# A change to a kernel

A Trainium2 kernel in Tile. Each change is traced through the code before it is run; then its result is given, and at the end why.

## The inputs

From the reference program:

~~~python
D_MODEL = 1024
BATCH = 1
SEQ = 256
DEPTH = 2
GRID_W = 64
CTX_LEN = 256
HEAD_DIM = 64
ATTN_WIDTH = D_MODEL // 2
RET_WIDTH = D_MODEL // 4
POOL_WIDTH = D_MODEL // 4
ATTN_Q_HEADS = ATTN_WIDTH // HEAD_DIM
ATTN_KV_HEADS = 2
ATTN_GROUP = ATTN_Q_HEADS // ATTN_KV_HEADS
KV_WIDTH = ATTN_KV_HEADS * HEAD_DIM
RET_HEADS = RET_WIDTH // HEAD_DIM
POOL_WINDOWS = (2, 4, 8, 16)
POOL_GROUP = POOL_WIDTH // len(POOL_WINDOWS)
MIX_WIDTH = ATTN_WIDTH + RET_WIDTH + POOL_WIDTH
IN_WIDTH = ATTN_WIDTH + 2 * KV_WIDTH + 4 * RET_WIDTH + POOL_WIDTH
Q_BLOCK = 128
RET_CHUNK = 128
ROPE_THETA = 10000.0
D_FF = ((8 * D_MODEL // 3 + 127) // 128) * 128
N_EXPERTS = 8
TOP_K = 2
N_DENSE = (DEPTH + 1) // 2
N_MOE = DEPTH // 2
NORM_EPS = 1e-6
kernel_name = 'hybrid_attn_retention_pool_moe_dit'
_drawn_inputs = setup_inputs
def setup_inputs(seed: int = 0) -> dict:
    key = jax.random.key(seed)
    ks = jax.random.split(key, 26)
    nrm = lambda k, shape, s: jax.random.normal(k, shape, jnp.float32) * s
    base_gamma = 1.0 - 2.0 ** (-5.0 - jnp.arange(RET_HEADS, dtype=jnp.float32))
    base_logit = jnp.log(base_gamma) - jnp.log1p(-base_gamma)
    return {
        'x': nrm(ks[0], (BATCH, SEQ, D_MODEL), 1.0),
        'c': nrm(ks[1], (BATCH, D_MODEL), 1.0),
        'ctx': nrm(ks[2], (BATCH, CTX_LEN, D_MODEL), 1.0),
        'c_ctx': nrm(ks[3], (D_MODEL,), 1.0),
        'w_mod': nrm(ks[4], (DEPTH, D_MODEL, 6 * D_MODEL), 0.5 * D_MODEL ** -0.5),
        'b_mod': nrm(ks[5], (DEPTH, 6 * D_MODEL), 0.02),
        'norm_pre_mix': 1.0 + nrm(ks[6], (DEPTH, D_MODEL), 0.05),
        'norm_post_mix': 1.0 + nrm(ks[7], (DEPTH, D_MODEL), 0.05),
        'norm_pre_ffn': 1.0 + nrm(ks[8], (DEPTH, D_MODEL), 0.05),
        'norm_post_ffn': 1.0 + nrm(ks[9], (DEPTH, D_MODEL), 0.05),
        'w_in': nrm(ks[10], (DEPTH, D_MODEL, IN_WIDTH), D_MODEL ** -0.5),
        'w_out': nrm(ks[11], (DEPTH, MIX_WIDTH, D_MODEL), MIX_WIDTH ** -0.5),
        'q_norm': 1.0 + nrm(ks[12], (DEPTH, HEAD_DIM), 0.05),
        'k_norm': 1.0 + nrm(ks[13], (DEPTH, HEAD_DIM), 0.05),
        'ret_decay_logit': jnp.broadcast_to(base_logit, (DEPTH, 2, RET_HEADS)) + nrm(ks[14], (DEPTH, 2, RET_HEADS), 0.1),
        'pool_w': nrm(ks[15], (DEPTH, len(POOL_WINDOWS), POOL_GROUP, POOL_GROUP), POOL_GROUP ** -0.5),
        'pool_scale': 1.0 + nrm(ks[16], (DEPTH, POOL_WIDTH), 0.05),
        'ffn_w1': nrm(ks[17], (N_DENSE, D_MODEL, D_FF), D_MODEL ** -0.5),
        'ffn_w3': nrm(ks[18], (N_DENSE, D_MODEL, D_FF), D_MODEL ** -0.5),
        'ffn_w2': nrm(ks[19], (N_DENSE, D_FF, D_MODEL), D_FF ** -0.5),
        'moe_router': nrm(ks[20], (N_MOE, D_MODEL, N_EXPERTS), D_MODEL ** -0.5),
        'moe_w1': nrm(ks[21], (N_MOE, N_EXPERTS, D_MODEL, D_FF), D_MODEL ** -0.5),
        'moe_w3': nrm(ks[22], (N_MOE, N_EXPERTS, D_MODEL, D_FF), D_MODEL ** -0.5),
        'moe_w2': nrm(ks[23], (N_MOE, N_EXPERTS, D_FF, D_MODEL), D_FF ** -0.5),
    }
def setup_inputs(seed=0):
    import zlib
    import numpy as np
    out = dict(_drawn_inputs(seed))
    spreads = {}
    factors = {'q_norm': 7.82, 'k_norm': 8.0}
    for name, (base, spread) in spreads.items():
        noise = np.random.default_rng([zlib.crc32(name.encode()), seed]).standard_normal(out[name].shape)
        drawn = base * np.exp(spread * noise) if base else spread * noise
        out[name] = __import__('jax').numpy.asarray(drawn.astype(out[name].dtype))
    for name, factor in factors.items():
        out[name] = (out[name] * factor).astype(out[name].dtype)
    return out
~~~

## The kernel

This version passes the check below. Parts that the changes do not touch are left out, as marked.

~~~python
import math
from contextlib import ExitStack
from itertools import chain
import numpy as np
import concourse.bass as bass
import concourse.tile as tile
from concourse import mybir
F32 = mybir.dt.float32
F32R = mybir.dt.float32r
I32 = mybir.dt.int32
AF = mybir.ActivationFunctionType
OP = mybir.AluOpType
DVE, ACT, PE = mybir.EngineType.DVE, mybir.EngineType.Activation, mybir.EngineType.PE
AX = mybir.AxisListType
PSUM = bass.MemoryType.PSUM
DRAM = bass.MemoryType.DRAM
D = 1024
KB = 8
SEQ = 256
FF = 2816
FB = 22
NE = 8
EPS = 1e-6
WINDOWS = (2, 4, 8, 16)
SLOTS = (128, 160, 128, 128, 128, 64, 64, 64)
RUNS = ((0,), (2,), (3,), (4,), (7,), (1, 6), (5,))
SCRATCH = 4096
RING2, RING3 = 3, 6
MA = 3
NFILL, SPL, FILLS = 2, 4, (1, 1)
SPIN0, SPIN1, SPIN2 = 15, 5, 2
LENT = {11: "few64"}
C_ID, C_TRI, C_IOTA, C_I8, C_CAP, C_COS, C_SIN, C_END = np.cumsum([0, 128, 128, 256, 8, 8, 128, 128]).tolist()
def shape_constants():
    c = np.zeros((128, C_END), np.float32)
    c[:, C_ID:C_ID + 128] = np.eye(128)
    c[:, C_TRI:C_TRI + 128] = np.triu(np.ones((128, 128)), 1)
    c[:, C_IOTA:C_IOTA + 256] = np.arange(256)
    c[:, C_I8:C_I8 + 8] = np.arange(8)
    c[:, C_CAP:C_CAP + 8] = SLOTS
    n = 16
    inv = (np.float32(10000.0) ** (-np.arange(n, dtype=np.float32) / n)).astype(np.float32)
    t = np.arange(SEQ)
    pos = np.stack([t // 64, t % 64], 1).astype(np.float32)
    ang = (pos[:, :, None] * inv).astype(np.float32).astype(np.float64)
    cos = np.stack([np.cos(ang), np.cos(ang)], 2).reshape(2, 128, 64)
    sin = np.stack([-np.sin(ang), np.sin(ang)], 2).reshape(2, 128, 64)
    for i in range(2):
        c[:, C_COS + 64 * i:C_COS + 64 * i + 64] = cos[i]
        c[:, C_SIN + 64 * i:C_SIN + 64 * i + 64] = sin[i]
    dist = (np.arange(384)[None, :] - 128 - np.arange(128)[:, None]).astype(np.float32)
    pool = np.zeros((4, SEQ, SEQ))
    for g, w in enumerate(WINDOWS):
        lo = np.clip(t - w // 2, 0, SEQ)
        hi = np.clip(t + w // 2, 0, SEQ)
        m = t[:, None]
        pool[g] = ((m >= lo) & (m < hi)) / (hi - lo) - (m == t)
    pool = pool.reshape(4, 2, 128, SEQ).transpose(2, 1, 0, 3).reshape(128, 2 * 4 * SEQ)
    return c, dist, np.ascontiguousarray(pool.astype(np.float32))
def finish(steps):
    for _ in steps:
        pass
def weave(main, side, ratio):
    due = 0.0
    for _ in main:
        due += ratio
        while due >= 1:
            due -= 1
            next(side, None)
class Net:
    def __init__(self, tc, I, out, dbg=None):
        self.tc, self.nc, self.I, self.out, self.dbg = tc, tc.nc, I, out, dbg or {}
    def dump(self, name, ap):
        if name in self.dbg:
            self.nc.gpsimd.dma_start(self.dbg[name], ap)
    def latest(self, *engines):
        done = self.nc.cur_bb.bb.instructions
        return [next(i for i in reversed(done) if i.engine == e) for e in engines]
    def behind(self, instructions):
        es = ExitStack()
        for i in instructions:
            es.enter_context(self.tc.issue_after(i))
        return es
    def mm(self):
        return self.ps.tile([128, 512], F32, name="mm", tag="mm", bufs=4)
    def at(self):
        return self.ps.tile([128, 512], F32, name="at", tag="at", bufs=self.nat)
    def md(self):
        return self.ps.tile([128, 512], F32, name="md", tag="md", bufs=1)
    def four(self):
        return [self.at(), self.at(), self.at(), self.md()]
    def s4(self, shape, name, dt=F32):
        return self.tmp.tile(shape, dt, name=name, tag="s4", bufs=5)
    def s2(self, shape, name, dt=F32):
        return self.tmp.tile(shape, dt, name=name, tag="s2", bufs=5)
    def junk(self):
        return self.tmp.tile([128, D], F32, name="junk", tag="junk", bufs=1)
    def features(self):
        return [self.tmp.tile([128, KB, 512], F32R, name=i, tag=i, bufs=1) for i in ("hh", "hl")]
    def rsqrt(self, y, x, pool, scale=1.0):
        v = self.nc.vector
        w = x.shape[-1]
        t = pool.tile([128, w], F32, name="rsq_t", tag="rsq_t", bufs=4)
        q = pool.tile([128, w], F32, name="rsq_q", tag="rsq_q", bufs=4)
        v.tensor_scalar(y.bitcast(I32), x.bitcast(I32), -0.5, float(0x5F3759DF), op0=OP.mult, op1=OP.add)
        v.tensor_mul(t, y, y)
        v.scalar_tensor_tensor(t, t, -3 / 16 * scale, x, op0=OP.mult, op1=OP.mult)
        v.scalar_tensor_tensor(y, t, 9 / 16 * scale, y, op0=OP.add, op1=OP.mult)
        v.tensor_mul(t, y, y)
        v.scalar_tensor_tensor(t, t, 64 / 9 / scale ** 2, x, op0=OP.mult, op1=OP.mult)
        v.scalar_tensor_tensor(q, t, -10 / 3, t, op0=OP.add, op1=OP.mult)
        v.scalar_tensor_tensor(y, q, 5.0, y, op0=OP.add, op1=OP.mult)
    def split(self, hi, lo, x):
        self.nc.scalar.activation(hi, x, AF.Copy)
        self.nc.vector.tensor_sub(lo, x, hi.bitcast(F32))
    def wload(self, src, a, n):
        tag = self.lent.pop(0) if self.lent else None
        if tag:
            t = self.work.tile([128, 2048], F32, name="w", tag=tag, bufs=MA if tag == "acts" else 1)
        else:
            r = self.rings[self.turn % len(self.rings)]
            self.turn += 1
            t = r.tile([128, 2048], F32, name="w", tag="w")
        self.nc.sync.dma_start(t, src)
        return t.rearrange("p (a n) -> p a n", a=a)
    def wsplit(self, x, place=None):
        a, n = x.shape[1], x.shape[2]
        if place is None:
            self.hturn += 1
            p = self.hls[self.hturn % len(self.hls)]
            place = [p.tile([128, 1024], F32R, name=i, tag=i) for i in ("wh", "wl")]
        h, l = place
        hv = h.rearrange("p (a n) -> p a n", a=a)
        lv = l.rearrange("p (a n) -> p a n", a=a)
        self.split(hv, lv, x)
        return hv, lv
    def block(self, src, n, k):
        return self.wload(src[k * n // 2048], 2048 // n, n)
    def units(self, src, n, back=False, pace=0, ahead=None, place=lambda k: None, order=None):
        a = 2048 // n
        for k in order or range(0, KB, a):
            w = ahead or self.block(src, n, k)
            ahead = None
            js = list(range(0, a, a // 2))
            if back and k + a == KB:
                js.reverse()
            for j in js:
                yield k + j, a // 2, self.wsplit(w[:, j:j + a // 2], place(k + j))
            self.fill(pace)
    def product(self, units, outs, op, tail):
        units = iter(units)
        total = KB
        done, held = 0, []
        first = True
        for k0, nk, w in units:
            if len(held) == 0 and total - done > tail * nk:
                for k in range(nk):
                    for t in outs:
                        op(outs[t], t, k0 + k, w[0][:, k], w[1][:, k], first, False)
                    first = False
                yield
# ... lines 162 to 164 left out
        n = sum(h[1] for h in held)
        for t in outs:
            i = 0
            for k0, nk, w in held:
                for k in range(nk):
                    i += 1
                    op(outs[t], t, k0 + k, w[0][:, k], w[1][:, k], first and i == 1, i == n)
            yield
    def mm3(self, out, a, b, start, stop):
        mm = self.nc.tensor.matmul
        mm(out, lhsT=a[0], rhs=b[0], start=start, stop=False)
        mm(out, lhsT=a[0], rhs=b[1], start=False, stop=False)
        mm(out, lhsT=a[1], rhs=b[0], start=False, stop=stop)
    def spin(self, p, n, w):
        for _ in range(n):
            self.nc.tensor.matmul(p[:, :w], lhsT=self.ident, rhs=self.cst[:, :w], start=True, stop=True)
    def setup(self):
        nc, tc, I = self.nc, self.tc, self.I
        k = self.const
        def con(shape, name, dt=F32):
            return k.tile(shape, dt, name=name)
        tmp_ = tc.tile_pool(name="tmp", bufs=1, reuse_waits="tile")
        tmp = tmp_.__enter__()
        cvec = tmp.tile([16, 128], F32, name="cvec")
# ... lines 189 to 195 left out
        rows = tmp.tile([52, 128], F32, name="rows")
# ... lines 197 to 207 left out
        cs = tmp.tile([16, 128], F32, name="cs")
# ... lines 209 to 231 left out
        self.gscr = self.scr.tile([2, 2, 2, D], F32, name="gscr")
    def decays(self):
        nc, I = self.nc, self.I
        con = lambda shape, name: self.const.tile(shape, F32, name=name)
# ... lines 236 to 238 left out
        na, u, s, s2, r_ = (tmp.tile([128, 16], F32, name=f"dec{i}", bufs=1) for i in range(5))
# ... lines 240 to 257 left out
    def source(self, i):
        src = self.I["x"] if i < 2 else self.I["ctx"]
        return src[(i % 2) * 128:(i % 2) * 128 + 128]
    def mod_group(self, l, g, ms=(), split=0):
        nc, I = self.nc, self.I
        tile_ = lambda name: self.tmp.tile([128, 512], F32, name=name, tag="mod", bufs=2)
# ... lines 264 to 307 left out
        def col(i, j0):
            dst = self.modc[l][i]
            nc.vector.tensor_copy(dst.rearrange("p m (j f) -> p f j m", j=2), tv[:, :, j0:j0 + 2, 0:2])
        def scale(i, gain):
            s = self.modc[l][i]
            f = self.fcol[:, gain:gain + 8]
            for m in range(2):
                nc.vector.scalar_tensor_tensor(s[:, m], s[:, m], 1.0, f, op0=OP.add, op1=OP.mult)
# ... lines 316 to 330 left out
    def fill(self, n=1):
        for _ in range(n):
            next(self.filler, None)
    def gate_tile(self, l, g, m):
        t = self.s4([128, D], "gate")
        s = self.gscr[l, g, m]
        self.nc.gpsimd.dma_start(t, bass.AP(tensor=s.tensor, offset=s.offset, ap=[[0, 128], [1, D]]))
        return t
    def rstd(self, src, junk, n=D):
        nc = self.nc
        w = len(src)
        ss = self.small.tile([128, w, 2], F32, name="ss", tag="ss", bufs=6)
        for i, pieces in enumerate(src):
            for j, x in enumerate(pieces):
                nc.scalar.activation(junk[i][:, :x.shape[-1]], x, AF.Square, accum_out=ss[:, i, j:j + 1])
        return self.scale(ss if len(src[0]) == 2 else ss[:, :, 0:1], n)
    def scale(self, ss, n, r=None):
        nc = self.nc
        w = ss.shape[1]
        ms = self.small.tile([128, w], F32, name="ms", tag="ms", bufs=6)
        if ss.shape[2] == 2:
            nc.vector.scalar_tensor_tensor(ms, ss[:, :, 0], n * EPS, ss[:, :, 1], op0=OP.add, op1=OP.add)
        else:
            nc.vector.tensor_scalar(ms, ss[:, :, 0], n * EPS, None, op0=OP.add)
        if r is None:
            r = self.small.tile([128, w], F32, name="rstd", tag="rstd", bufs=6)
        self.rsqrt(r, ms, self.small, n ** 0.5)
        return r
    def begin(self, xin, hh, hl, wq):
        nc, v = self.nc, self.nc.vector
        A, B = self.modc[0][:2]
# ... lines 362 to 367 left out
        for q in range(4):
# ... lines 369 to 390 left out
            for b, t in enumerate(tr):
# ... lines 392 to 396 left out
                for m in range(2):
# ... lines 398 to 400 left out
                    else:
                        v.tensor_scalar(h[:, c], t[:, c], A[:, m, k:k + 1], B[:, m, k:k + 1], op0=OP.mult, op1=OP.add)
                self.split(hh[:, k], hl[:, k], h)
            yield
    def table_tiles(self):
        T = lambda name, *shape: self.tmp.tile([128, *shape], F32, name=name)
        return ([T(f"gain{l}", 2, 64) for l in range(2)],
                [T(f"rope{l}", 2, 2, 2, 64) for l in range(2)],
                [T(name, 384) for name in ("dist", "rf", "rb")])
    def tables(self):
        nc, v, I = self.nc, self.nc.vector, self.I
# ... lines 412 to 423 left out
        for gain, rope in zip(self.gain, self.rope):
            v.tensor_scalar(gain[:, 0], gain[:, 0], 0.125, None, op0=OP.mult)
            for i in range(2):
                for t in range(2):
# ... lines 428 to 430 left out
                    for h in range(2):
                        v.tensor_mul(r5[:, :, h], sinv[:, t, :, h], g5[:, :, 1 - h])
        v.tensor_scalar(rf, dist, 0.0, None, op0=OP.max)
        v.tensor_scalar(rb, dist, -1.0, 0.0, op0=OP.mult, op1=OP.max)
    def prenorm(self, l, which, m, hh, hl):
        nc = self.nc
        A, B = self.modc[l][which], self.modc[l][which + 1]
# ... lines 438 to 443 left out
        for k0 in range(0, KB, 2):
# ... lines 445 to 451 left out
            for k in range(2):
# ... lines 453 to 455 left out
                else:
                    nc.vector.tensor_scalar(h[:, k], p[:, 256 * k:256 * k + 256], a, b, op0=OP.mult, op1=OP.add)
            self.split(hh[:, k0:k0 + 2, c], hl[:, k0:k0 + 2, c], h)
    def postnorm(self, l, which, tiles, src, g):
        nc = self.nc
# ... lines 461 to 472 left out
    def mixer(self, l, pool, xin=None):
        nc, I = self.nc, self.I
        v = nc.vector
        need = l == 0
        QT = (0, 1, 2, 3) if need else (0, 1)
        QN = 128 * len(QT)
        rate = 2 if need else 1
        hh, hl = self.features() if need else self.fh
        s4, s2 = self.s4, self.s2
        sl = lambda shape, name, dt=F32: pool.tile(shape, dt, name=name, tag="sl", bufs=4)
# ... lines 483 to 486 left out
        ahead = self.tc.tile_pool(name=f"early{l}", bufs=1, side="right", reuse_waits="tile")
        early = ahead.__enter__()
        def tok(cols, n, tiles, evac, ahead=None, tail=1):
            out = {t: self.mm() for t in tiles}
            def op(o, t, k, wh, wl, start, stop):
                s = slice(t * 128, t * 128 + 128)
                self.mm3(o[:, :n], (hh[:, k, s], hl[:, k, s]), (wh, wl), start, stop)
            yield from self.product(self.units(I["w_in"][l, cols // 256:(cols + n) // 256], n, pace=rate * 512 // n, ahead=ahead), out, op, tail)
            for t in tiles:
                evac(t, out[t])
        qk = {}
        def ev_q(t, p):
            if t not in qk:
                qk[t] = sl([128, 10, 64], "qk")
            nc.scalar.activation(qk[t][:, 0:8].rearrange("p h d -> p (h d)"), p, AF.Copy)
        vt = pool.tile([128, 4, 128], F32, name="vt")
        def ev_kv(t, p):
            if t not in qk:
                qk[t] = sl([128, 10, 64], "qk")
            nc.scalar.activation(qk[t][:, 8:10].rearrange("p h d -> p (h d)"), p[:, 0:128], AF.Copy)
            nc.scalar.activation(vt[:, t], p[:, 128:256], AF.Copy)
        qT = early.tile([128, 8, QN], F32R, name="qT")
        kT = early.tile([128, 2, 2, 512], F32R, name="kT")
        def prep(t):
# ... lines 511 to 515 left out
            ss = self.small.tile([128, 10], F32, name="qss", tag="qss")
            v.tensor_reduce(ss[:, :nh], sq[:, :nh], axis=AX.X, op=OP.add)
            v.tensor_scalar(ss[:, :nh], ss[:, :nh], 1.0 / 64, EPS, op0=OP.mult, op1=OP.add)
            r = self.small.tile([128, 10], F32, name="qr", tag="qr")
# ... lines 520 to 560 left out
        if xin is not None:
            more, self.filler = self.filler, iter(())
            ready = self.begin(xin, hh, hl, I["w_in"][l, 0:2])
            next(ready)
            load_tables = self.tables()
# ... lines 566 to 576 left out
        else:
            proj = tok(512, 256, (2, 3, 0, 1), ev_kv, self.ahead, KB)
            next(proj)
            next(proj)
            self.prenorm(l, 0, 0, hh, hl)
            finish(chain(proj, tok(0, 512, QT, ev_q)))
        self.dump(f"qT{l}", qT.bitcast(F32))
        self.dump(f"kT{l}", kT.bitcast(F32))
        mha, mla = (pool.tile([128, 4, QN], F32R, name=f"mixa{i}") for i in range(2))
        def attend():
# ... lines 587 to 589 left out
            for pr in range(4):
                kv = pr // 2
                pT = {}
                for h in (2 * pr, 2 * pr + 1):
# ... lines 594 to 596 left out
                    for t in QT:
# ... lines 598 to 603 left out
                        mx = self.small.tile([128, 1], F32, name="mx", tag="mx", bufs=4)
                        v.tensor_reduce(mx, sp[:, :n], axis=AX.X, op=OP.max, negate=True)
                        sm = self.small.tile([128, 1], F32, name="sm", tag="sm", bufs=4)
                        pe = s2([128, 512], "pe")
# ... lines 608 to 629 left out
        def project_qk():
            out = {b: self.mm() for b in range(4)}
            def op_qk(o, b, k, wh, wl, start, stop):
                n = QN if b < 2 else 512
                s = slice(b * 128, b * 128 + 128)
                self.mm3(o[:, :n], (wh[:, s], wl[:, s]), (hh[:, k, :n], hl[:, k, :n]), start, stop)
            yield from self.product(self.units(I["w_in"][l, 3:5], 512, pace=rate), out, op_qk, 1)
            qq, kk = self.features()
# ... lines 638 to 653 left out
        rv = sl([128, 4, 256], "rv")
        sg = sl([128, len(QT), 256], "sg")
        pp = sl([128, len(QT), 256], "pp")
        def ev_gp(t, p):
            nc.scalar.activation(sg[:, t], p[:, 0:256], AF.Copy)
            v.tensor_copy(pp[:, t], p[:, 256:512])
        def values():
            yield from tok(1280, 256, (0, 1, 2, 3), lambda t, p: nc.scalar.activation(rv[:, t], p[:, :256], AF.Copy))
            r3 = rv.rearrange("p t (h d) -> p (t h) d", d=64)
            mu = self.small.tile([128, 16], F32, name="mu", tag="mu", bufs=1)
            v.tensor_reduce(mu, r3, axis=AX.X, op=OP.add)
            v.tensor_scalar(mu, mu, 1.0 / 64, None, op0=OP.mult)
            v.tensor_tensor(r3, r3, mu[:, :, None].to_broadcast([128, 16, 64]), op=OP.subtract)
        def pool_tokens():
            band, ys = [], []
            for m in range(2):
                t = pool.tile([128, 4, 256], F32, name="band", tag="band", bufs=2)
                nc.sync.dma_start(t, I["band"][:, m * 1024:(m + 1) * 1024].rearrange("p (g t) -> p g t", g=4))
                band.append(t)
            wp = pool.tile([128, 2, 128], F32, name="wp")
# ... lines 674 to 695 left out
            mp.extend(pool.tile([128, 2, QN], F32R, name="mp", tag="band", bufs=2) for _ in range(2))
# ... lines 697 to 705 left out
        if need:
            res = self.es.enter_context(self.tc.tile_pool(name="res", bufs=1, side="right", reuse_waits="tile"))
            self.res_t = [res.tile([128, D], F32, name=f"res{i}") for i in range(2)]
            self.ctx_pool = self.tc.tile_pool(name="resc", bufs=1, side="right", reuse_waits="tile")
            res = self.ctx_pool.__enter__()
            self.res_t += [res.tile([128, D], F32, name=f"res{i}") for i in (2, 3)]
            for i in range(4):
                nc.gpsimd.dma_start(self.res_t[i], self.source(i))
        else:
            self.ctx_pool.__exit__(None, None, None)
            more = self.es.enter_context(self.tc.tile_pool(name="ring2", bufs=RING2, side="right", reuse_waits="tile"))
            self.rings = [self.ring] * 4 + [more] * RING2
            self.route = self.es.enter_context(self.tc.tile_pool(name="route", bufs=1, side="right", reuse_waits="tile"))
            self.router()
        def mixed(k, s):
            return (mha[:, k, s], mla[:, k, s]) if k < 4 else [t[:, k % 2, s] for t in (mr if k < 6 else mp)]
# ... lines 722 to 736 left out
        def retain():
            ro = sl([128, len(QT), 4, 64], "ro")
            pair = []
            for hd in range(4):
                dd = decay.pop(0)
                dx, dc = dd[:, 0], dd[:, 1]
                if hd < 3:
                    decay.append(decay_table(hd + 1))
                def win(d):
                    return bass.AP(tensor=d.tensor, offset=d.offset, ap=[list(d.ap[0]), [128, 2], [1, 256]])
                def scores(r, kt, q0, d):
                    sp = self.at()
                    for i, t in enumerate((kt + 1, kt)):
                        s = slice(t * 128, t * 128 + 128)
                        for j, q in enumerate((ret["qd"], ret["qz"])):
                            nc.tensor.matmul(sp[:, i * 256:i * 256 + 256], lhsT=ret["kp"][:, hd, s], rhs=q[:, hd, q0:q0 + 256],
                                             start=j == 0, stop=j == 1)
                    v.tensor_tensor(r, sp.rearrange("p (a q) -> p a q", a=2), win(d), op=OP.mult)
# ... lines 755 to 764 left out
                if hd % 2:
                    op = self.at()
                    for side in range(len(sides)):
                        n = len(sides[side])
                        for b in range(n):
                            for i, (h, x) in enumerate(pair):
# ... lines 771 to 782 left out
        def normed(p, ro, b):
            nq = len(QT)
            nt = nq * 2
            x = p[:, :QN].rearrange("p (t h d) -> p t h d", h=2, d=64)
# ... lines 787 to 789 left out
            var = self.small.tile([128, 8], F32, name="var", tag="var")
            v.tensor_reduce(var[:, :nt].rearrange("p (t h) -> p t h", h=2), sq[:, :nq], axis=AX.X, op=OP.add)
            v.tensor_scalar(var[:, :nt], var[:, :nt], 1.0 / 64, EPS, op0=OP.mult, op1=OP.add)
            rr = self.small.tile([128, 8], F32, name="rr", tag="rr")
# ... lines 794 to 805 left out
        order = (2, 3, 0, 1) if need else QT
        outs = {(t, i): self.mm() for t in order for i in range(1 if need else 2)}
        def op_out(o, to, k, wh, wl, start, stop):
            t, i = to
            s = slice(t * 128, t * 128 + 128)
            c = slice(0, 512) if need else slice(i * 512, i * 512 + 512)
            self.mm3(o, mixed(k, s), (wh[:, c], wl[:, c]), start, stop)
        w = I["w_out"][l]
        if need:
            side = self.product(self.units(w[0:2], 512, back=True, pace=1), outs, op_out, 1)
        else:
            side = self.product(self.units(w, 1024, pace=1, order=(0, 2, 6, 4)), outs, op_out, 2)
        weave(retain(), side, 0.75 if need else 1.5)
        finish(side)
        if need:
            more = {(t, 1): o for t, o in zip(order, self.four())}
            outs.update(more)
            u = self.units(w[2:4], 512, pace=1,
                           place=lambda k: [sl([128, 1024], "wx", F32R) for _ in range(2)] if k >= 4 else None)
            finish(self.product(u, more, op_out, 4))
        g = {}
        if need:
            post = lambda t: self.postnorm(l, 0, (t,), [[outs[t, 0], outs[t, 1]]], g)
            for t in order[:2]:
                post(t)
            self.rest = lambda: [post(t) for t in order[2:]]
        else:
            self.logits([[outs[t, 0], outs[t, 1]] for t in order])
    def router(self):
        nc, v = self.nc, self.nc.vector
        A, B = self.modc[1][2], self.modc[1][3]
        early = lambda shape, name: self.route.tile(shape, F32, name=name)
# ... lines 838 to 853 left out
    def product_router(self, src):
        nc = self.nc
        xT = self.tmp.tile([128, KB, 256], F32, name="xT", tag="hh", bufs=1)
# ... lines 857 to 875 left out
    def logits0(self):
        self.l0 = self.small.tile([128, 2, NE], F32, name="l0", bufs=1)
        self.nc.vector.tensor_copy(self.l0, self.product_router(self.res_t))
    def logits(self, outs):
        nc, v = self.nc, self.nc.vector
        res, l0 = self.res_t[:2], self.l0
        gate = self.gate_tile(1, 0, 0)
        pn = [self.s4([128, D], "pn") for _ in outs]
        halves = [(t, half, slice(half * 512, half * 512 + 512)) for t in range(2) for half in range(2)]
        ss = self.small.tile([128, 2, 2], F32, name="ss", tag="ss", bufs=6)
        for t, half, c in halves:
            nc.scalar.activation(self.junk()[:, :512], outs[t][half], AF.Square, accum_out=ss[:, t, half:half + 1])
            v.tensor_mul(pn[t][:, c], outs[t][half], gate[:, c])
        r = self.scale(ss, D)
        f = self.product_router(pn)
        ss = self.small.tile([128, 2, 2], F32, name="ss", tag="ss", bufs=6)
# ... lines 892 to 897 left out
        for t in range(2):
            v.scalar_tensor_tensor(self.lgt[:, t], l0[:, t], self.rs[:, t:t + 1], self.bias, op0=OP.mult, op1=OP.add)
    def up(self, h, hh, hl, c):
        o, (wh, wl) = h
        for k in range(KB):
            self.mm3(o[:, c], (wh[:, k], wl[:, k]), (hh[:, k, c], hl[:, k, c]), k == 0, k == KB - 1)
    def dense(self, pool):
        nc, I = self.nc, self.I
        v = nc.vector
        hh, hl = self.features()
        acc = [pool.tile([128, D], F32, name=f"acc{t}") for t in range(4)]
        fb = 0
        for part, nb in enumerate((6, 6, 6, 4)):
            ah = pool.tile([128, 6, 512], F32R, name="ah", tag="ah", bufs=1)
            al = pool.tile([128, 6, 512], F32R, name="al", tag="al", bufs=1)
            for b0 in range(0, nb, 2):
# ... lines 914 to 916 left out
                if fb + b0 == 0:
                    self.prenorm(0, 2, 1, hh, hl)
                    parts.append(split(1))
                    with self.behind(self.latest(DVE, ACT)):
# ... lines 921 to 926 left out
                else:
                    steps = None
                    for m in (1, 0):
                        if m == 0:
                            self.prenorm(0, 2, m, hh, hl)
                        for b in blocks:
                            for h in b:
                                self.up(h, hh, hl, slice(256 * m, 256 * m + 256))
                for b in range(2):
                    if steps:
                        for h, c in steps[2 * b:2 * b + 2]:
                            self.up(h, hh, hl, c)
                    (h1, _), (h3, _) = blocks[b]
                    g = self.s2([128, 512], "g")
# ... lines 941 to 972 left out
        g = {m: self.gate_tile(0, 1, m) for m in (1, 0)}
        self.fh = hh, hl = self.features()
        self.ahead = self.block(I["w_in"][1, 2:3], 256, 0)
        for m in (1, 0):
            for t in (2 * m, 2 * m + 1):
                self.postnorm(0, 1, (t,), [[acc[t][:, 0:512], acc[t][:, 512:]]], g)
            if m:
                self.prenorm(1, 0, m, hh, hl)
                self.fill(NFILL)
    def experts(self, pool):
        nc, I = self.nc, self.I
        v = nc.vector
        sm = lambda shape, name, dt=F32: pool.tile(shape, dt, name=name)
        cst = self.cst
        i8 = cst[:, C_I8:C_I8 + 8]
        onesr = pool.tile([128, 128], F32R, name="onesr", tag="G", bufs=1)
        tri = pool.tile([128, 128], F32R, name="tri", tag="GT", bufs=1)
        v.tensor_copy(onesr, self.ones)
        v.tensor_copy(tri, cst[:, C_TRI:C_TRI + 128])
        A, B = self.modc[1][2], self.modc[1][3]
# ... lines 993 to 996 left out
        many = [128, 2, NE, NE]
        beat = sm([128, 2, NE, 2 * NE], "beat")
        this, other = lg[:, :, :, None].to_broadcast(many), lg[:, :, None].to_broadcast(many)
# ... lines 1000 to 1007 left out
        idle = self.at()
        self.spin(idle, SPIN1, 512)
        p = self.at()
        for t in range(2):
            for s in range(t + 1):
                nc.tensor.matmul(p[:, t * 8:t * 8 + 8], lhsT=tri if s == t else onesr, rhs=sel[:, s],
                                 start=s == 0, stop=s == t)
        for s in range(2):
            nc.tensor.matmul(p[:, 16:24], lhsT=onesr, rhs=sel[:, s], start=s == 0, stop=s == 1)
        self.spin(idle, SPIN2, 512)
        w0 = sm([128, 2], "w0")
        v.tensor_mul(w0, rs, sel[:, :, 0].bitcast(F32))
        before = sm([128, 3, NE], "before")
        v.tensor_copy(before, p[:, :24].rearrange("p (t e) -> p t e", t=3))
        cnt = before[:, 2]
        accs = pool.tile([128, 2, D], F32, name="macc", tag="hT", bufs=1)
        pieces = [accs[:, t, c:c + 512] for t in range(2) for c in (0, 512)]
        iota = cst[:, C_IOTA:C_IOTA + 256]
        def places(name, base, n, rk, w, bufs):
            P = pool.tile([128, 2, 128], F32, name=name, tag=name, bufs=bufs)
            for t in range(2):
                v.tensor_scalar(P[:, t].rearrange("p (a s) -> p a s", s=n),
                                iota[:, None, base:base + n].to_broadcast([128, 128 // n, n]), rk(t), w(t) if w else None,
                                op0=OP.is_equal, **(dict(op1=OP.mult) if w else {}))
            return P
        def gather(base, n, rk, w):
            P = places("P", base, n, rk, w, 1)
            if n < 128:
                few = pool.tile([128, 4, 8 * n], F32, name="few", tag=f"few{n}", bufs=1)
                xs = few[:, 0].rearrange("p (k s) -> p k s", s=n)
            else:
                xh = pool.tile([128, KB, 128], F32R, name="xh", tag="xh", bufs=1)
                xl = pool.tile([128, KB, 128], F32R, name="xl", tag="xl", bufs=1)
            for q in range(2):
                p = self.at()
                for k in range(4):
                    d = (4 * q + k) * 128
                    for t in range(2):
                        nc.tensor.matmul(p[:, k * 128:k * 128 + n], lhsT=res[t][:, d:d + 128], rhs=P[:, t, :n],
                                         start=t == 0, stop=t == 1)
                xg = xs[:, 4 * q:4 * q + 4] if n < 128 else pool.tile([128, 4, 128], F32, name="xg", tag="xg", bufs=1)
                for k in range(4):
                    kk = 4 * q + k
                    a, b = A[:, 0, kk:kk + 1], B[:, 0, kk:kk + 1]
                    if q:
                        nc.scalar.activation(xg[:, k, :n], p[:, k * 128:k * 128 + n], AF.Identity, scale=a, bias=b)
                    else:
                        v.tensor_scalar(xg[:, k, :n], p[:, k * 128:k * 128 + n], a, b, op0=OP.mult, op1=OP.add)
                s = slice(4 * q, 4 * q + 4)
                if n == 128:
                    self.split(xh[:, s], xl[:, s], xg)
            return (xh, xl) if n == 128 else (xs, few)
        def act(n, h1, h3, w, before, few):
            nb = w // 128
            c = w if n == 128 else max(128, w * n // 128)
            r = w * n // c
            s1 = pool.tile([128, 512], F32, name="mg", tag="mg", bufs=2)
# ... lines 1065 to 1069 left out
            if n == 128:
                a = before[-1][2] if len(before) % 2 else pool.tile([128, 4, 512], F32R, name="ma2", tag="acts", bufs=MA)
                o = a[:, 2 * (len(before) % 2):][:, :2]
                self.split(o[:, 0, :w], o[:, 1, :w], p[:, :w])
                o = o.rearrange("p i (b s) -> p i b s", s=128)
                return o[:, 0], o[:, 1], a
            g = few[:, 1 + len(before) // 2, 4 * n * (len(before) % 2):][:, :4 * n]
            nc.scalar.activation(g[:, :nb * n].rearrange("p (j i s) -> p i j s", i=c // 128, s=n),
                                 p[:, :nb * n].rearrange("p (i j s) -> p i j s", i=c // 128, s=n), AF.Copy)
            return (g.rearrange("p (b s) -> p b s", s=n),)
        def up(w1, w3, xs, ns):
            aT = [[] for _ in xs]
            late = []
            for c0 in range(0, FF, 512):
# ... lines 1084 to 1091 left out
                for i, w in enumerate((w1, w3)):
                    for k0, nk, t, us in self.units2(w, c0, n, 128 in ns):
                        for x, h, m in zip(xs, hs, ns):
                            if m < 128:
                                c = max(128, n * m // 128)
                                for k in range(k0, k0 + nk):
                                    for j in range(n // c):
# ... lines 1099 to 1109 left out
                        late = ()
                late = (dst.append(act(m, h1, h3, n, dst, x[1])) for m, x, (h1, h3), dst, n in zip(ns, xs, hs, aT, [n] * len(ns)))
                if c0 + n == FF:
                    finish(late)
# ... lines 1114 to 1134 left out
        def combine(base, n, rk, gt_, y, first, last=False):
            sums = []
            p = self.at()
            G = places("G", base, n, rk, None, 1)
# ... lines 1139 to 1142 left out
            GT = pool.tile([128, 256], F32R, name="GT", tag="GT", bufs=1)
            nc.scalar.activation(GT, p[:, :256], AF.Copy)
            gcol = pool.tile([128, 1], F32, name="gcol", tag="gcol", bufs=2)
# ... lines 1146 to 1151 left out
            ys = pool.tile([128, 4, 512], F32R, name="ys", tag="acts", bufs=MA)
# ... lines 1153 to 1157 left out
            for t in range(2):
                for half in range(2):
                    o = sums[2 * t + half] if last else self.at()
                    r = slice(0, 128) if n == 128 else slice(64 * half, 64 * half + 64)
                    for i, x in enumerate(parts[half % len(parts)]):
                        nc.tensor.matmul(o, lhsT=GT[r, t * 128:(t + 1) * 128], rhs=x[r], start=i == 0 and not last, stop=i == 1)
                    a = pieces[2 * t + half]
# ... lines 1165 to 1169 left out
        def weights(e, static):
            def at_(name):
                a = I[name]
                return a[e] if static else a[bass.ds(e, 1)].rearrange("o b p n -> (o b) p n")
            w1, w3, w2 = at_("moe_w1"), at_("moe_w3"), at_("moe_w2")
            return w1, w3, lambda f: w2[f // 2]
        def ready(pos, t):
            ns = [min(128, SLOTS[pos] - b) for b in range(0, SLOTS[pos], 128)]
            t[pos] = ns, []
            for i, n in enumerate(ns):
                if pos:
                    t[pos][1].append(gather(128 * i, n, lambda t: rankp[:, t, pos:pos + 1], lambda t: rs[:, t:t + 1]))
                else:
                    t[pos][1].append(gather(0, n, lambda t: before[:, t, 0:1], first_w))
                yield
        def last_gate():
            g = pool.tile([128, D], F32, name="fgate", tag="xh", bufs=1)
            s = self.gscr[1, 1, 0]
            nc.gpsimd.dma_start(g, bass.AP(tensor=s.tensor, offset=s.offset, ap=[[0, 128], [1, D]]))
            return g
        def output(outs, src, g):
            for t in range(2):
                ss = self.small.tile([128, 1, 2], F32, name="ss", tag="ss", bufs=6)
                for half in range(2):
                    c = slice(half * 512, half * 512 + 512)
                    junk = pool.tile([128, 512], F32, name="junk", tag="mg", bufs=2)
                    nc.scalar.activation(junk, src[2 * t + half], AF.Square, accum_out=ss[:, 0, half:half + 1])
                    v.tensor_mul(outs[2 * t + half], src[2 * t + half], g[:, c])
                r = self.scale(ss, D)
                for half in range(2):
                    c = slice(half * 512, half * 512 + 512)
                    v.scalar_tensor_tensor(outs[2 * t + half], outs[2 * t + half], r, res[t][:, c], op0=OP.mult, op1=OP.add)
                    nc.sync.dma_start(self.out[t * 128:(t + 1) * 128, c], outs[2 * t + half])
        first = True
        cur = {}
        first_w = lambda t: w0[:, t:t + 1]
        finish(ready(0, cur))
        with self.behind(self.latest(DVE, ACT)):
# ... lines 1208 to 1254 left out
            v.tensor_sub(over[:, :NE], cnt, capE)
            v.tensor_scalar(over[:, :NE], over[:, :NE], 0.0, None, op0=OP.max)
            v.tensor_reduce(over[:, NE:NE + 1], over[:, :NE], axis=AX.X, op=OP.max)
            overi = sm([128, NE + 1], "overi", I32)
            v.tensor_copy(overi, over)
            rest = sm([128, 2, NE], "rest")
            v.tensor_tensor(rest, rank, capE[:, None].to_broadcast([128, 2, NE]), op=OP.subtract)
        for i, run in enumerate(RUNS):
            if i == 1:
                n_over = nc.values_load(overi[0:1, NE:NE + 1], min_val=0, max_val=SEQ)
            if i == len(RUNS) - 1:
                fgate = last_gate()
            ups, w2s = [], []
            for pos in run:
                ns, xs = cur[pos]
                if pos == 0:
                    w1, w3, w2 = weights(0, True)
                else:
                    e = nc.values_load(orderi[0:1, pos:pos + 1], engines=[mybir.EngineType.SP], min_val=0, max_val=NE - 1)
                    w1, w3, w2 = weights(e, False)
                ups.append(up(w1, w3, xs, ns))
                w2s.append(w2)
            nxt = {}
            side = chain(*(ready(pos, nxt) for pos in (RUNS[i + 1] if i + 1 < len(RUNS) else ())))
            hold = self.behind([] if i else routed)
            for c, aTs in enumerate(zip(*ups)):
                if c > 0:
                    next(side, None)
                else:
                    hold.close()
            finish(side)
            *_, yss = zip(*(down(w2, aT, cur[pos][0]) for pos, aT, w2 in zip(run, aTs, w2s)))
            for pos, ys in zip(run, yss):
                for b, (n, y) in enumerate(zip(cur[pos][0], ys)):
                    sums = combine(128 * b, n, lambda t: rankp[:, t, pos:pos + 1], lambda t: gatep[:, t, pos:pos + 1], y, first,
                                   i == len(RUNS) - 1)
                    first = False
            cur = nxt
        outs = pool.tile([128, 4, 512], F32, name="outs", tag="few64", bufs=1)
        outs = [outs[:, i] for i in range(4)]
        output(outs, sums, fgate)
        for a, o in zip(pieces, sums):
            nc.scalar.activation(a, o, AF.Copy)
        with self.tc.If(n_over > 0):
            with self.tc.For_i(0, NE, 1) as e:
                n_e = nc.values_load(overi[0:1, bass.ds(e, 1)], min_val=0, max_val=SEQ)
                for base in (0, 128):
                    with self.tc.If(n_e > base):
                        col = pool.tile([128, 2, 2, 1], F32, name="col", tag="col", bufs=1)
                        nc.sync.dma_start(col[:, 0], rest[:, :, bass.ds(e, 1)])
                        nc.sync.dma_start(col[:, 1], gate[:, :, bass.ds(e, 1)])
                        w1, w3, w2 = weights(e, False)
                        rk = lambda t: col[:, 0, t]
                        for aT in up(w1, w3, [gather(base, 128, rk, lambda t: rs[:, t:t + 1])], [128]):
                            pass
                        for y, in down(w2, aT, [128]):
                            pass
                        combine(base, 128, rk, lambda t: col[:, 1, t], y, False)
            output(outs, pieces, last_gate())
    def units2(self, w, c0, n, split):
        a = 2048 // n
        for k in range(0, KB, a):
            t = self.wload(w[c0 // 256 + k // a], a, n)
            yield k, a, t, [self.wsplit(t[:, j:j + a // 2]) for j in range(0, a, a // 2)] if split else None
    def run(self, upto=9):
        tc, nc = self.tc, self.nc
        with ExitStack() as es:
            self.es = es
            def pools(es, **bufs):
                p = lambda n, **a: es.enter_context(tc.tile_pool(name=f"{n}_{part}", reuse_waits="tile", **a))
                for n, b in bufs.items():
                    setattr(self, n, p(n, bufs=b, space=PSUM) if n == "ps" else p(n, bufs=b))
            self.const = es.enter_context(tc.tile_pool(name="const", bufs=1))
            self.small = es.enter_context(tc.tile_pool(name="small", bufs=2))
            self.ring = es.enter_context(tc.tile_pool(name="ring", bufs=4))
            self.rings, self.turn, self.lent = [self.ring], 0, []
            self.scr = es.enter_context(tc.tile_pool(name="scr", bufs=1, space=DRAM))
            self.nat, part = 3, "setup"
            with ExitStack() as trunk:
                pools(trunk, ps=1, hl=3, tmp=1)
                self.hls, self.hturn = [self.hl], 0
                self.setup()
                part = "mix0"
                with ExitStack() as ph:
                    pools(ph, work=1)
                    xin = []
                    for i in range(4):
                        t = self.s4([128, D], "xin")
                        nc.sync.dma_start(t, self.source(i))
                        xin.append(t)
                    self.filler = chain(*(self.mod_group(l, g) for l, g in ((0, 1), (0, 2))))
                    self.mixer(0, self.work, xin)
                    self.fill(99)
                for i in range(4):
                    self.dump(f"x0_{i}", self.res_t[i])
                if upto < 1:
                    return
                part = "dense"
                with ExitStack() as ph:
                    pools(ph, hx=1, work=1)
                    self.hls = [self.hl] * 3 + [self.hx]
                    self.filler = chain(self.mod_group(1, 0, (0, 1), KB), self.mod_group(1, 1, (0,), KB), self.mod_group(1, 2, (0,), SPL))
                    self.dense(self.work)
                for i in range(4):
                    self.dump(f"y0_{i}", self.res_t[i])
                if upto < 2:
                    return
                part = "mix1"
                with ExitStack() as ph:
                    pools(ph, work=1)
                    self.hls = [self.hl]
                    self.mixer(1, self.work)
                    self.fill(99)
                for i in range(2):
                    self.dump(f"x1_{i}", self.res_t[i])
                if upto < 3:
                    return
            self.nat, part = 4, "moe"
            pools(es, ps=1, hl=4, work=1)
            self.hls = [self.hl]
            more = es.enter_context(tc.tile_pool(name="ring3", bufs=RING3, side="right", reuse_waits="tile"))
            n = self.turn % len(self.rings)
            self.rings, self.turn = self.rings[n:] + self.rings[:n] + [more] * RING3, 0
            self.lent = [LENT.get(i) for i in range(max(LENT) + 1)]
            self.experts(self.work)
_ONE = ("ffn_w1", "ffn_w3", "ffn_w2", "moe_router", "moe_w1", "moe_w3", "moe_w2", "x", "c", "ctx")
_INS = ("x", "c", "ctx", "c_ctx", "w_mod", "b_mod", "norm_pre_mix", "norm_post_mix", "norm_pre_ffn", "norm_post_ffn",
        "w_in", "w_out", "q_norm", "k_norm", "ret_decay_logit", "pool_w", "pool_scale", "ffn_w1", "ffn_w3", "ffn_w2",
        "moe_router", "moe_w1", "moe_w3", "moe_w2")
def blocks(w, *widths):
    out, c = [], 0
    for n in widths:
        a = 2048 // n
        x = w[..., c:c + n].reshape(*w.shape[:-2], -1, a, 128, n)
        out.append(np.moveaxis(x, -3, -2).reshape(*w.shape[:-2], -1, 128, 2048))
        c += n
    return np.concatenate(out, -3)
def packed(name, a):
    if name == "w_in":
        return blocks(a, 512, 256, 512, 256, 512)
    if name == "w_out":
        return np.stack([blocks(a[0], 512, 512), blocks(a[1], 1024)])
    if name == "w_mod":
        first = blocks(a[0, :, :2 * D], *[256] * 8).reshape(2, 4, 128, 2048)[::-1].swapaxes(0, 1).reshape(8, 128, 2048)
        rest = blocks(a, 2048, 2048, 2048).reshape(2, 3, 8, 128, 2048)
        return np.stack([np.stack([first, *rest[0, 1:]]), rest[1]])
    if name in ("moe_w1", "moe_w3"):
        return blocks(a, *[512] * 5, 256)
    if name in ("ffn_w1", "ffn_w3"):
        return blocks(a, *[256] * 11)
    if name in ("moe_w2", "ffn_w2"):
        return blocks(a, 1024)
    return a
def host_arrays(inputs):
    arrays = {}
    for name in _INS:
        a = np.asarray(inputs[name])
        if name in _ONE:
            a = a.reshape(a.shape[1:])
        arrays[name] = np.ascontiguousarray(packed(name, a))
    arrays["cst"], arrays["dist"], arrays["band"] = shape_constants()
    return arrays
def kernel(**inputs):
# ... lines 1418 to 1420 left out
    arrays, I = {}, {}
    for name, a in host_arrays(inputs).items():
        arrays[f"in_{name}_dram"] = a
        I[name] = nc.dram_tensor(f"in_{name}_dram", a.shape, mybir.dt.from_np(a.dtype), kind="ExternalInput").ap()
    out = nc.dram_tensor("out_0_dram", (SEQ, D), F32, kind="ExternalOutput").ap()
# ... lines 1426 to 1430 left out
~~~

## The check

Each version is built for the chip and then run in the instruction-level simulator with its race detector on. The run must end, and the outputs must be finite and agree with the reference within bounds. A version can fail by a data race, a semaphore race, a deadlock, NaN or inf, wrong values, a read of memory that it has not written, or a refusal by the build. The simulator fills memory that was never written with NaN and refuses most reads of bytes that still belong to an earlier tile. Tile gives a tile its slot at its first write; tiles of one tag take their slots in the order in which the code first writes them, while other ready work may be reordered; a deadlock over slots is found when the kernel is built.

## Change 1, to the kernel above

~~~diff
--- before.py
+++ after.py
@@ -22,14 +22,13 @@
 NE = 8
 EPS = 1e-6
 WINDOWS = (2, 4, 8, 16)
-SLOTS = (128, 160, 128, 128, 128, 64, 64, 64)
-RUNS = ((0,), (2,), (3,), (4,), (7,), (1, 6), (5,))
+SLOTS = (64, 160, 128, 128, 64, 64, 64, 64)
+RUNS = ((0,), (2,), (4,), (3,), (5,), (1, 6), (7,))
 SCRATCH = 4096
 RING2, RING3 = 3, 6
-MA = 3
+MA = 5
 NFILL, SPL, FILLS = 2, 4, (1, 1)
 SPIN0, SPIN1, SPIN2 = 15, 5, 2
-LENT = {11: "few64"}
 C_ID, C_TRI, C_IOTA, C_I8, C_CAP, C_COS, C_SIN, C_END = np.cumsum([0, 128, 128, 256, 8, 8, 128, 128]).tolist()
 def shape_constants():
     c = np.zeros((128, C_END), np.float32)
@@ -114,13 +113,9 @@
         self.nc.scalar.activation(hi, x, AF.Copy)
         self.nc.vector.tensor_sub(lo, x, hi.bitcast(F32))
     def wload(self, src, a, n):
-        tag = self.lent.pop(0) if self.lent else None
-        if tag:
-            t = self.work.tile([128, 2048], F32, name="w", tag=tag, bufs=MA if tag == "acts" else 1)
-        else:
-            r = self.rings[self.turn % len(self.rings)]
-            self.turn += 1
-            t = r.tile([128, 2048], F32, name="w", tag="w")
+        r = self.rings[self.turn % len(self.rings)]
+        self.turn += 1
+        t = r.tile([128, 2048], F32, name="w", tag="w")
         self.nc.sync.dma_start(t, src)
         return t.rearrange("p (a n) -> p a n", a=a)
     def wsplit(self, x, place=None):
@@ -1033,7 +1028,7 @@
         def gather(base, n, rk, w):
             P = places("P", base, n, rk, w, 1)
             if n < 128:
-                few = pool.tile([128, 4, 8 * n], F32, name="few", tag=f"few{n}", bufs=1)
+                few = pool.tile([128, 4, 8 * n], F32, name="few", **(dict(tag="acts", bufs=MA) if n == 64 else dict(tag="few32", bufs=1)))
                 xs = few[:, 0].rearrange("p (k s) -> p k s", s=n)
             else:
                 xh = pool.tile([128, KB, 128], F32R, name="xh", tag="xh", bufs=1)
@@ -1290,7 +1285,7 @@
                                    i == len(RUNS) - 1)
                     first = False
             cur = nxt
-        outs = pool.tile([128, 4, 512], F32, name="outs", tag="few64", bufs=1)
+        outs = pool.tile([128, 4, 512], F32, name="outs", tag="acts", bufs=MA)
         outs = [outs[:, i] for i in range(4)]
         output(outs, sums, fgate)
         for a, o in zip(pieces, sums):
@@ -1327,7 +1322,7 @@
             self.const = es.enter_context(tc.tile_pool(name="const", bufs=1))
             self.small = es.enter_context(tc.tile_pool(name="small", bufs=2))
             self.ring = es.enter_context(tc.tile_pool(name="ring", bufs=4))
-            self.rings, self.turn, self.lent = [self.ring], 0, []
+            self.rings, self.turn = [self.ring], 0
             self.scr = es.enter_context(tc.tile_pool(name="scr", bufs=1, space=DRAM))
             self.nat, part = 3, "setup"
             with ExitStack() as trunk:
@@ -1370,12 +1365,11 @@
                 if upto < 3:
                     return
             self.nat, part = 4, "moe"
-            pools(es, ps=1, hl=4, work=1)
+            pools(es, ps=1, hl=3, work=1)
             self.hls = [self.hl]
             more = es.enter_context(tc.tile_pool(name="ring3", bufs=RING3, side="right", reuse_waits="tile"))
             n = self.turn % len(self.rings)
             self.rings, self.turn = self.rings[n:] + self.rings[:n] + [more] * RING3, 0
-            self.lent = [LENT.get(i) for i in range(max(LENT) + 1)]
             self.experts(self.work)
 _ONE = ("ffn_w1", "ffn_w3", "ffn_w2", "moe_router", "moe_w1", "moe_w3", "moe_w2", "x", "c", "ctx")
 _INS = ("x", "c", "ctx", "c_ctx", "w_mod", "b_mod", "norm_pre_mix", "norm_post_mix", "norm_pre_ffn", "norm_post_ffn",
~~~

### Trace

1. The diff, hunk by hunk.
- Constants: `SLOTS` position 0 goes 128→64 and position 4 goes 128→64; `RUNS` reordered to 0, 2, 4, 3, 5, (1,6), 7; `MA` 3→5 (bufs of tag "acts"); `LENT` removed. `C_CAP` takes the new `SLOTS`.
- `wload`: the lending branch goes; every weight block comes from `self.rings`, tag "w".
- `gather`: the 64-row `few` moves from tag "few64" (bufs 1) to "acts" (bufs `MA`); the 32-row one stays "few32".
- `outs` moves from "few64" to "acts".
- `run`: `self.lent` dropped in both places; moe pool `hl` bufs 4→3.

2. Leftover names. `self.lent` and `LENT` appear only in lines that the diff removes. `RUNS` still covers positions 0 to 7 once each. Closed.

3. SBUF per partition, change only. `few` at n=64 is [128, 4, 512] fp32 = 8192 B, as are "ma2", "ys" and `outs`, so the "acts" slot size stays 8192 B.
- "acts" 3→5 slots: +16384 B.
- "few64" gone: −8192 B.
- `hl` one buffer fewer on "wh" and "wl", each [128, 1024] × 4 B = 4096 B: −8192 B.
The net is 0 B, so the moe phase needs what it needed before.

4. Does `hl=3` deadlock? `units2` makes two `wsplit` pairs per block: `range(0, a, a // 2)` has two entries. Two live "wh" tiles fit in three slots; the next block's second pair waits for the matmuls on the earlier pair, which do not depend on it. The lines of `down` that use `wsplit` are left out.

5. Slots of "acts", run by run. `up` has six chunks: `range(0, FF, 512)` gives five of 512 and one of 256. For a 128-row group, `act` allocates "ma2" when `len(before) % 2` is 0, that is at chunks 0, 2, 4: three tiles, all live until `down`. For a 64-row group `act` writes into `few[:, 1 + len(before) // 2]`, rows 1 to 3, no new tile. `ready` for the next run is stepped at c>0, so its `few` is written before this run's `down`.
- Run (0): few0, next is position 2 (xh/xl). Then ys. Peak 2.
- Run (2): three ma2 plus few4 = 4; ys makes 5 at most.
- Run (4): few4, ys. Peak 2.
- Run (3): three ma2 plus few5, ys: 5 at most.
- Run (5): few5, few6 (position 1 uses xh and "few32", ns = [128, 32]), ys: 3.
- Run (1,6): few6, three ma2, few7 = 5. ys needs a sixth. `*_, yss = zip(*(down(...)...))` exhausts both `down` generators before any `combine`, so ma2 and few6 have their last readers earlier than ys in program order and release without ys.
- Run (7): few7, ys, then `outs`.
No cycle in the printed lines. A tile inside `down`, which is left out, could add to this; it is not guessed at.

6. "xh" with bufs 1 under the new order. Position 2 is gathered during run (0), position 3 during run (4), position 1 during run (5); each time the running group is 64-row, so the previous xh has no pending reader that waits on it. `last_gate()` takes tag "xh" at i=6, after run (1,6) has read xh. Closed by the alternation in `RUNS`. "few64" single-slot conflicts vanish with the tag.

7. Position 0 at 64 rows. `gather(0, n, lambda t: before[:, t, 0:1], first_w)` with n=64: `places` writes P as [128, 2, 64] per t with `iota[:, None, 0:64]` broadcast, the matmul reads `P[:, t, :64]`, xs is written at `[:, k, :64]`. All reads are of written bytes. Position 0 is the static expert: `weights(0, True)`. With 256 tokens × top 2 over 8 experts the mean count is 512/8 = 64. A count over 64 for expert 0 is therefore about as likely as not, and positions 4 and 5, at 64 rows, hold mid-ranked experts that can also pass 64. So `n_over > 0` becomes plausible, and the `If` body can execute where the earlier capacities (128 on five positions) likely skipped it.

8. Values in the overflow path. `rest = rank − capE`; `gather(base, 128, rk, ...)` picks tokens with rest in 0..127, then 128..255; tokens already served have rest < 0 and match no iota value. At the 64-row positions, tokens with rank ≥ 64 in the main pass match no column of P or G. `combine(..., False)` adds into `pieces`, which `nc.scalar.activation(a, o, AF.Copy)` filled from `sums`. `output(outs, pieces, last_gate())` recomputes from `res`, which `output` only reads. The arithmetic is consistent; how `capE` is formed for expert 0 sits in lines 1208 to 1254, left out.

9. `outs` in "acts" across the `If`. `outs` is first written in `output(outs, sums, fgate)` and written again inside the `If`, so it holds one of five slots for the whole block. Inside: `up(..., [128])` makes three ma2, `combine` makes ys: 1 + 3 + 1 = 5, exactly `MA`. Per loop trip those four release before the next trip. The count fits without a spare.

10. Ordering in the overflow path. Does the second `output` race the first? Writes to `outs` follow the DMA reads of `outs` as a tracked dependency on the same tile. `self.out` is written twice from the sync queue: first outside the `If`, then inside. The Trainium skill, "DMA: Bandwidth & Descriptors", states that sharing a queue does not order two DMAs and only the completion semaphore does. Test: the second DMA reads `outs[2*t+half]`, whose rewrite by `v.tensor_mul` must wait for completion of the first DMA that read that same piece into the same slice of `self.out`. That chain orders them. `col` is loaded by `nc.sync.dma_start` from `rest` and `gate`, both written earlier, and each of `col[:, 0, t]`, `col[:, 1, t]` is covered.

11. Dtypes. "acts" now mixes F32 (`few`, `outs`) with F32R (ma2, ys); each tile is written under its own dtype before being read, and no DMA casts. The last run is still a 64-row position, so the `last` branch of `combine` sees the same shapes. The removed lent load carried no wait other than its slot.

12. Weighing. Space is neutral, names are clean, and the "acts" count reaches five but not six at any point where release depends on the newcomer. No fault is certain. The possible ones, in order: a slot deadlock at build if omitted lines of `down` or `combine` hold another "acts" tile, and a fault in the overflow block, which is now likely to run. The riskiest new access is `outs` living in "acts" across the `If`; `MA = 5` closes it. The forecast is a pass, with moderate confidence.

Verdict before the run: it passes the check (chance of passing: 66 in 100).

### Result

The version deadlocked.

~~~text
DeadlockException: Deadlock detected!
Tile ma2_12650 (needed by I-12461, BassTileLoopBlock from kernel.py::1294) is waiting for a slot of tag 'acts' of pool 'work_moe' (bufs=5); only 1 of that tag's slots is held (by outs_12407), but this control-flow block can't start until as many are free as its body uses.
If the tiles on a line above must be live at the same time, raise bufs= for their tag or give some of them another tag.
  line 1420, in kernel: with tile.TileContext(nc) as tc:
~~~

## Trying a fix

The message says that one `ma2` tile of the loop block at line 1294 wants a slot of "acts" (bufs=5), that `outs_12407` alone holds one, and that the block cannot start until as many are free as its body uses. The body goes through "acts" twice, for `base` 0 and 128, with three "ma2" and a `ys` each time: at least eight tiles over five slots. It therefore likely claims all five, not the four of step 9. `outs` cannot be released first, since `output(outs, pieces, last_gate())` writes it after the loop. The line that moved `outs` from "few64" to "acts" set this off. A repair can end the first tile's life before the loop. Another slot could again be claimed by the body, and another tag beside the five "acts" slots would cost space. A second tile, made after the loop, does it, as `last_gate()` already does on the single slot of "xh". No other printed "acts" tile crosses the block.

~~~diff
--- before.py
+++ after.py
@@ -1306,5 +1306,6 @@
                             pass
                         combine(base, 128, rk, lambda t: col[:, 1, t], y, False)
-            output(outs, pieces, last_gate())
+            outs = pool.tile([128, 4, 512], F32, name="outs", tag="acts", bufs=MA)
+            output([outs[:, i] for i in range(4)], pieces, last_gate())
     def units2(self, w, c0, n, split):
         a = 2048 // n
~~~

The first `outs` now ends with its four DMAs, so all five "acts" slots can come free before the loop; the second is first written when the body's tiles are done. Space is unchanged. The two sets of DMAs to `self.out` no longer share a tile. The loop's claim on the first tile's slot should put it between them. A race there or a further hidden fault is possible, but a pass is more likely. Chance of passing: 82 in 100.

The patched version passed the check.

The run confirms that the build passes once the first `outs` ends before the loop and a second is made after it. The patched version was not run on a chip. The patch cures the fault for the check and keeps the whole change. No race was reported at `self.out`, but the result does not show whether the overflow block executed.

## Why change 1 failed

The deciding rule comes from the message: a control-flow block needs, before it starts, as many free slots of a tag as its body uses, so a tile that lives across the block without being used in it must leave that many free. One slot was held and four were free, so the body must use all five. The message does not print the body's count. That the two unrolled copies of `base` raise it above four is inferred from the printed code, and lines 1114 to 1134, which hold the whole of `down`, are left out. In the original kernel `outs` sat in "few64", a tag that the body never takes, because `gather(base, 128, ...)` skips the `n < 128` branch.

On a chip. The build stops while the instructions are being ordered, so no program exists and nothing reaches a chip.

The trace in hindsight. Step 9 reached the place and closed it wrongly: "1 + 3 + 1 = 5, exactly `MA`" and "The count fits without a spare." It assumed that slots at a loop are handed out by peak liveness, as in straight-line code, and it counted one `base` only, while `for base in (0, 128)` is a Python loop that puts two copies in the body. The printed code showed the new condition: the change made the tile held across `tc.For_i` share a tag with the body's tiles. The patched version still has that shared tag, but no tile of it is held across the loop.

Step 12 repeated the error with "`MA = 5` closes it" and placed the deadlock risk in omitted lines. Steps 7, 8 and 10 concern whether the overflow block executes and what it computes and orders when it does, which has no bearing on a stop at build. Step 7 miscounts the earlier capacities as "128 on five positions": the old `SLOTS` has 128 on four positions and 160 on one. The space sum of step 3 recounts correctly.

To carry over. When a tile stays live across a control-flow block such as `tc.For_i`, check whether the body allocates the same tag. Count the tiles of that tag in the body, unrolled Python loops included: the body may use that many slots, up to all that the tag has, and where the body does not use the held tile itself, the slots it uses must be free at entry. A body with more tiles than slots can still build, as the patched version shows, when no tile is held across it; a peak-liveness count does not settle it.
